# A change to a kernel

A Trainium2 kernel in raw Bass. Each change is traced through the code before it is run; then its result is given, and at the end why.

## The inputs

From the reference program:

~~~python
D_MODEL = 1024
BATCH = 1
SEQ = 1024
DEPTH = 1
BRANCH_WIDTH = D_MODEL // 2
HEAD_DIM = 64
N_BRANCH = 4
CONV_WIDTH_A = BRANCH_WIDTH
CONV_K = 3
NSA_HEADS = BRANCH_WIDTH // HEAD_DIM
NSA_KV_GROUPS = 2
NSA_REP = NSA_HEADS // NSA_KV_GROUPS
NSA_WIDTH = NSA_HEADS * HEAD_DIM
KV_WIDTH = NSA_KV_GROUPS * HEAD_DIM
CMP_BLOCK = 32
CMP_STRIDE = 16
SLC_BLOCK = 64
SLC_TOPN = 16
WIN = 512
Q_BLOCK = 128
NEG = -1e30
FORCE = 1e6
POOL_WINDOWS = (2, 4, 8, 16)
POOL_GROUPS = len(POOL_WINDOWS)
POOL_GROUP_DIM = BRANCH_WIDTH // POOL_GROUPS
POOL_WIDTH = BRANCH_WIDTH
SGU_CHUNK = 128
SGU_GROUPS = 4
SGU_WIDTH = BRANCH_WIDTH
SGU_GROUP_DIM = SGU_WIDTH // SGU_GROUPS
D_FF = 2816
FF_CONV_K = 3
RMS_EPS = 1e-6
IN_SPLITS = (CONV_WIDTH_A, CONV_WIDTH_A, CONV_WIDTH_A, NSA_WIDTH, 6 * KV_WIDTH, 3 * NSA_HEADS,
             POOL_WIDTH, 2 * SGU_WIDTH, N_BRANCH * D_MODEL)
N_IN = sum(IN_SPLITS)
kernel_name = 'hybrid_gated_parallel_mixer'
_drawn_inputs = setup_inputs
def setup_inputs(seed: int = 0) -> dict:
    key = jax.random.key(seed)
    k = jax.random.split(key, 20)
    f32 = jnp.float32
    nrm = lambda kk, shape: jax.random.normal(kk, shape, f32)
    L = DEPTH
    return {
        'x': nrm(k[0], (BATCH, SEQ, D_MODEL)),
        'norm1_g': 1.0 + 0.1 * nrm(k[1], (L, D_MODEL)),
        'w_in': nrm(k[2], (L, D_MODEL, N_IN)) * D_MODEL ** -0.5,
        'conv_a_w': nrm(k[3], (L, CONV_K, CONV_WIDTH_A)) * CONV_K ** -0.5,
        'qk_norm_g': 1.0 + 0.1 * nrm(k[4], (L, 4, HEAD_DIM)),
        'cmp_pe': 0.5 * nrm(k[5], (L, 2, CMP_BLOCK, HEAD_DIM)),
        'cmp_w1': nrm(k[6], (L, 2, CMP_BLOCK * HEAD_DIM, HEAD_DIM)) * (CMP_BLOCK * HEAD_DIM) ** -0.5,
        'cmp_w2': nrm(k[7], (L, 2, HEAD_DIM, HEAD_DIM)) * HEAD_DIM ** -0.5,
        'pool_w': nrm(k[8], (L, POOL_GROUPS, POOL_GROUP_DIM, POOL_GROUP_DIM)) * POOL_GROUP_DIM ** -0.5,
        'pool_scale': 1.0 + 0.1 * nrm(k[9], (L, POOL_WIDTH)),
        'sgu_norm_g': 1.0 + 0.1 * nrm(k[10], (L, SGU_WIDTH)),
        'sgu_w': nrm(k[11], (L, SGU_GROUPS, SGU_CHUNK, SGU_CHUNK)) * SGU_CHUNK ** -0.5,
        'sgu_b': 1.0 + 0.1 * nrm(k[12], (L, SGU_GROUPS, SGU_CHUNK)),
        'w_branch': nrm(k[13], (L, N_BRANCH, BRANCH_WIDTH, D_MODEL)) * BRANCH_WIDTH ** -0.5,
        'w_o': nrm(k[14], (L, D_MODEL, D_MODEL)) * D_MODEL ** -0.5,
        'norm2_g': 1.0 + 0.1 * nrm(k[15], (L, D_MODEL)),
        'w_up': nrm(k[16], (L, D_MODEL, 2 * D_FF)) * D_MODEL ** -0.5,
        'conv_ff_w': nrm(k[17], (L, FF_CONV_K, D_FF)) * FF_CONV_K ** -0.5,
        'w_down': nrm(k[18], (L, D_FF, D_MODEL)) * D_FF ** -0.5,
    }
def setup_inputs(seed=0):
    import zlib
    import numpy as np
    out = dict(_drawn_inputs(seed))
    spreads = {}
    factors = {'qk_norm_g': 8.0, 'sgu_norm_g': 2.76}
    for name, (base, spread) in spreads.items():
        noise = np.random.default_rng([zlib.crc32(name.encode()), seed]).standard_normal(out[name].shape)
        drawn = base * np.exp(spread * noise) if base else spread * noise
        out[name] = __import__('jax').numpy.asarray(drawn.astype(out[name].dtype))
    for name, factor in factors.items():
        out[name] = (out[name] * factor).astype(out[name].dtype)
    return out
~~~

## The kernel

This version passes the check below. Parts that the changes do not touch are left out, as marked.

~~~python
from contextlib import ExitStack
import numpy as np
import concourse.bass as bass
from concourse import mybir
ALU = mybir.AluOpType
ACT = mybir.ActivationFunctionType
F32 = mybir.dt.float32
F32R = mybir.dt.float32r
BF16 = mybir.dt.bfloat16
AX = mybir.AxisListType.X
P = 128
S = 1024
DM = 1024
BW = 512
HD = 64
GROUPS = 2
REP = 4
N_BRANCH = 4
CMP_STRIDE = 16
CMP_BLOCK = 32
WIN = 512
# ... lines 22 to 25 left out
TT = S // P
KT = DM // P
BK = BW // P
FT = D_FF // P
HALF = 512
NCMP = (S - CMP_BLOCK) // CMP_STRIDE + 1
CW = NCMP + 1
# ... lines 33 to 38 left out
COL_POOL = COL_GATE + 3 * GROUPS * REP
COL_SGU = COL_POOL + BW
COL_MERGE = COL_SGU + 2 * BW
QW = REP * HD
# ... lines 43 to 49 stand in the diff
CHAN = C_PS + BK
SBUF_BASE = 16512
KB = 1024
class Chain:
    def __init__(self, eng, sem):
        self.eng, self.sem, self.n, self.base, self.at = eng, sem, 0, 0, 0
    def enter(self, i, per_turn):
        self.base, self.at, self.per_turn = i * per_turn, self.n, per_turn
    def leave(self, turns):
        assert self.n - self.at == self.per_turn, (self.n - self.at, self.per_turn)
        self.n, self.base = self.at + turns * self.per_turn, 0
# ... lines 61 to 63 left out
    def wait(self):
        self.eng.wait_ge(self.sem, self.base + self.n)
    def link(self, ins):
        self.mark(ins)
        self.wait()
# ... lines 69 to 72 left out
def after(eng, semaphore, base, n):
    if n > 0:
        eng.wait_ge(semaphore, base + n)
def attention_tasks():
    tasks = []
    for i in range(TT):
        first = max(0, i - WIN // P)
        tasks.append((i, "slc", 0, (i + 1) * P, i + 1))
# ... lines 81 to 107 stand in the diff
        def sem(name):
            return ctx.enter_context(nc.semaphore(name))
        actT_h = place("actT_h", 0, [P, KT, S], F32R)
        actT_l = place("actT_l", 32, [P, KT, S], F32R)
        outb_h = place("outb_h", 64, [P, BK, S], F32R)
        outb_l = place("outb_l", 80, [P, BK, S], F32R)
        x_in = place("x_in", 64, [P, TT, DM], F32)
        w1 = place("w1", 72, [P, 2, L16, HD], F32)
        kcT = place("kcT", 88, [P, 2, S], F32)
# ... lines 117 to 137 stand in the diff
        ckd = place("ckd", 187.5, [CW, 2, 2, HD], F32)
        ring_h = place("ring_h", 104, [P, 2, 1024], F32R)
        ring_l = place("ring_l", 112, [P, 2, 1024], F32R)
        merged = place("merged", 120, [P, KT, S], F32)
        x2 = place("x2", 120, [P, TT, DM], F32)
        sig = place("sig", 152, [P, 2, S], F32)
        conv_c = place("conv_c", 160, [P, 2, S], F32)
# ... lines 145 to 182 left out
        def small(name, shape, dt=F32):
            n = int(np.prod(shape[1:])) * (2 if dt == BF16 else 4)
            t = place(name, cur[0], shape, dt)
            cur[0] += -(-n // 32) * 32 / KB
            assert cur[0] <= 207.8, cur[0]
            return t
        ident = small("ident", [P, P])
        identb = small("identb", [P, P], BF16)
        tri = small("tri", [P, P], BF16)
        wstart = small("wstart", [P, P], BF16)
        cmask = small("cmask", [P, TT, CW], BF16)
        gains = small("gains", [P, 4, HD])
        chan = small("chan", [P, CHAN])
        graw = small("graw", [P, KT, GW])
        glog = small("glog", [P, TT, GW])
        any31 = small("any31", [P, 1])
        ssq = small("ssq", [P, TT])
        xa = small("xa", [P, 2, 4])
        qa = small("qa", [P, 6])
# ... lines 202 to 217 stand in the diff
        pe_rows = place("pe_rows", 187.5, [2 * L16, P], F32)
        bank = ctx.enter_context(nc.psum_tensor("bank", [P, 8, HALF], F32))
        flat = bank[:, :, :].rearrange("p b n -> p (b n)")
        x_loaded = [sem(f"x_loaded{t}") for t in range(TT)]
        const_loaded = sem("const_loaded")
# ... lines 223 to 244 left out
        qkh_done = sem("qkh_done")
# ... lines 246 to 249 left out
        c_pe = sem("c_pe")
        c_act = sem("c_act")
# ... lines 252 to 266 stand in the diff
        ph_done = sem("ph_done")
        pl_done = sem("pl_done")
# ... lines 269 to 315 left out
        passed = sem("passed")
# ... lines 317 to 418 left out
        def _(pool):
            nc.gpsimd.memset(ident[:, :], 0.0).then_inc(consts_made, 1)
            nc.gpsimd.memset(tri[:, :], 0.0).then_inc(consts_made, 1)
            nc.gpsimd.memset(wstart[:, :], 0.0).then_inc(consts_made, 1)
            nc.gpsimd.memset(cmask[:, :, :], 0.0).then_inc(consts_made, 1)
            nc.gpsimd.memset(any31[:, :], 1.0).then_inc(consts_made, 1)
            nc.gpsimd.memset(zc[:, :], 0.0).then_inc(consts_made, 1)
            pool.wait_ge(consts_made, 6)
            nc.gpsimd.affine_select(out=ident[:, :], in_=ident[:, :], compare_op=ALU.not_equal, fill=1.0,
                                    base=0, pattern=[[-1, P]], channel_multiplier=1).then_inc(consts_made, 1)
            nc.gpsimd.affine_select(out=tri[:, :], in_=tri[:, :], compare_op=ALU.is_ge, fill=NEG,
                                    base=0, pattern=[[-1, P]], channel_multiplier=1).then_inc(consts_made, 1)
            nc.gpsimd.affine_select(out=wstart[:, :], in_=wstart[:, :], compare_op=ALU.is_gt, fill=NEG,
                                    base=0, pattern=[[1, P]], channel_multiplier=-1).then_inc(consts_made, 1)
            nc.gpsimd.affine_select(out=cmask[:, :, :], in_=cmask[:, :, :], compare_op=ALU.is_ge, fill=NEG,
                                    base=1 - CMP_BLOCK, pattern=[[P, TT], [-CMP_STRIDE, CW]],
                                    channel_multiplier=1).then_inc(consts_made, 1)
            nc.gpsimd.affine_select(out=any31[:, :], in_=any31[:, :], compare_op=ALU.is_ge, fill=0.0,
                                    base=1 - CMP_BLOCK, pattern=[[0, 1]], channel_multiplier=1).then_inc(consts_made, 1)
# ... lines 438 to 449 stand in the diff
            pool.wait_ge(v_mm, TT)
            pool.dma_start(sgu_g[:, :], sgu_norm_g[0].partition_broadcast(P)).then_inc(sguc_loaded, 16)
# ... lines 452 to 455 left out
            nc.gpsimd.affine_select(out=sgu_w32[:, :, :], in_=sgu_w32[:, :, :], compare_op=ALU.is_ge, fill=0.0,
                                    base=0, pattern=[[0, BK], [-1, P]], channel_multiplier=1).then_inc(sguw_masked, 1)
        @block.scalar
        def _(act):
            for t in range(TT + 2):
                if t < TT:
                    act.wait_ge(x_loaded[t], 16)
                    nc.scalar.activation(junk[:, :], x_in[:, t, :], ACT.Square,
                                         accum_out=ssq[:, t:t + 1]).then_inc(sq_done, 1)
# ... lines 465 to 476 left out
            with act.Fori(0, GROUPS) as g:
# ... lines 478 to 492 left out
                for t in range(TT + 1):
                    if t < TT:
# ... lines 495 to 497 left out
                        nc.scalar.activation(proj[:, t % 2, QW:PW], bank[:, 2 * (t % 2) + 1, 0:PW - QW],
                                             ACT.Copy).then_inc(pcopy_done, 1)
                    if t >= 1:
                        evacuate_transposes(t - 1)
                    if t < TT:
# ... lines 503 to 506 left out
                        d = dup[:, t % 2, :, :]
                        nc.scalar.activation(d[:, 0:REP, 0:HD].bitcast(F32R), qkn[:, 0:REP, :], ACT.Copy)
                        kd = d[:, 4:8, :].rearrange("p (t a) (u d) -> p t a u d", a=2, u=2)
                        for ty in range(2):
                            nc.scalar.activation(kd[:, ty, 0, :, :].bitcast(F32R),
                                                 qkn[:, 4 + ty, :].unsqueeze(1).broadcast_to([P, 2, HD]), ACT.Copy)
# ... lines 513 to 519 stand in the diff
                    ins = nc.scalar.activation(h1[:, j, 0:NCMP], bank[0:HD, 7, j * HD:j * HD + NCMP], ACT.Silu,
                                               bias=cbias[:, j:j + 1])
                ins.then_inc(c_act, 1)
                act.wait_ge(c_dve, g * 3 + 2)
                nc.scalar.activation(qr[0:NCMP, 0:1], qa[0:NCMP, 0:1], ACT.Sqrt).then_inc(c_act, 1)
                act.wait_ge(c_pe, g * 3 + 3)
                nc.scalar.activation(kcAB[:, :, 0:NCMP], bank[:, 4, 0:2 * CW].rearrange("p (a n) -> p a n", a=2)[:, :, 0:NCMP],
# ... lines 527 to 559 stand in the diff
                nc.scalar.activation(dst, src, ACT.Copy).then_inc(ph_done, 1)
            def high_ring(turn, per, m, c, slot):
                act.wait_ge(piece_loaded[slot], turn * (per // 2 * 16) + (m // 2 * 16 + 16))
                act.wait_ge(mm_done, turn * per + (c + 1))
                nc.scalar.activation(ring_h[:, slot, :], raw[:, slot, :], ACT.Copy).then_inc(ph_done, 1)
            def merge(b, turn, m0, c0, t0, last=False):
                for a in range(2):
                    for p in (2 * a, 2 * a + 1):
                        if not (last and p == 3):
                            high_ring(turn, 4, m0 + p + 1, c0 + p + 1, (p + 1) % 2)
                        if p == 2 * a:
                            act.wait_ge(mm_done, turn * 4 + (2 + c0 + p + 1))
                            act.wait_ge(acc_done, turn * 2 + (t0 + a + 1))
                            nc.scalar.activation(sig[:, a, :], flat[:, p * 1024:(p + 1) * 1024], ACT.Sigmoid).then_inc(sig_done, 1)
# ... lines 574 to 686 left out
        def _(dve):
# ... lines 688 to 703 left out
            for t in range(TT + 2):
                if t < TT:
                    dve.wait_ge(sq_done, t + 1)
                    xs = xa[:, t % 2, :]
                    nc.vector.tensor_scalar(xs[:, 0:1], ssq[:, t:t + 1], 1.0 / DM, EPS, ALU.mult, ALU.add).then_inc(xa_done, 1)
# ... lines 709 to 712 left out
                if 1 <= t <= TT:
# ... lines 714 to 717 left out
                    src = bank[:, 2 * b:2 * b + 2, :].rearrange("p b (k n) -> p (b k) n", n=P)
                    nc.vector.tensor_tensor(xv[:, b, :, :], src, chan[:, C_G1:C_G1 + KT].unsqueeze(2).broadcast_to([P, KT, P]),
                                            ALU.mult).then_inc(xv_done, 1)
                if t >= 2:
                    b = (t - 2) % 2
                    dve.wait_ge(xh_done, t - 1)
                    cols = slice((t - 2) * P, (t - 1) * P)
                    nc.vector.tensor_tensor(actT_l[:, :, cols], xv[:, b, :, :], actT_h[:, :, cols].bitcast(F32),
                                            ALU.subtract).then_inc(xl_done, 1)
# ... lines 727 to 734 stand in the diff
                    dve.wait_ge(wph_done, g * SPLITS + c + 1)
                    nc.vector.tensor_tensor(wp_piece(wp_l, c), raw_piece(c), wp_piece(wp_h, c).bitcast(F32),
                                            ALU.subtract).then_inc(wpl_done, 1)
                for t in range(TT + 1):
                    if t < TT:
# ... lines 740 to 742 left out
                        kv = pr[:, QW:QW + 6 * HD].rearrange("p (t d) -> p t d", d=HD)
                        k = kv[:, 2:6:2, :]
                        nc.vector.tensor_copy(glog[:, t, :], pr[:, QW + 6 * HD:PW]).then_inc(glog_done, 1)
# ... lines 746 to 750 left out
                        nc.vector.tensor_scalar(qa[:, :], qt[:, :], 1.0 / HD, EPS, ALU.mult, ALU.add).then_inc(qa_done, 1)
# ... lines 752 to 755 left out
                    if t < TT:
# ... lines 757 to 759 left out
                        nc.vector.tensor_tensor(qkn[:, 0:4, :], qkn[:, 0:4, :], gains[:, 0:1, :].broadcast_to([P, 4, HD]), ALU.mult)
                        nc.vector.tensor_tensor(qkn[:, 4:6, :], qkn[:, 4:6, :], gains[:, 2:4, :], ALU.mult).then_inc(qn_done, 1)
                        dve.wait_ge(qkh_done, g * TT + t + 1)
                        d = dup[:, t % 2, :, :]
                        nc.vector.tensor_tensor(d[:, 0:REP, HD:P], qkn[:, 0:4, :], d[:, 0:REP, 0:HD], ALU.subtract)
                        kd = d[:, 4:8, :].rearrange("p (t a) (u d) -> p t a u d", a=2, u=2)
# ... lines 766 to 781 stand in the diff
                ch.link(nc.vector.tensor_scalar(ck[0:NCMP, :], ck[0:NCMP, :], qy[0:NCMP, 0:1], None, ALU.mult))
                ch.link(nc.vector.tensor_tensor(ck[0:NCMP, :], ck[0:NCMP, :], gains[0:NCMP, 1, :], ALU.mult))
# ... lines 784 to 825 stand in the diff
                nc.vector.tensor_tensor(dst, src, hi.bitcast(F32), ALU.subtract).then_inc(pl_done, 1)
            def low_ring(turn, m, slot):
                low(turn, 4, m, ring_l[:, slot, :], raw[:, slot, :], ring_h[:, slot, :])
            def merge(b, turn, m0, c0, t0, last=False):
                for a in range(2):
# ... lines 831 to 842 left out
                    else:
                        nc.vector.tensor_tensor(dst, dst, sig[:, a, :], ALU.add).then_inc(acc_done, 1)
# ... lines 845 to 1038 left out
        def _(pe):
# ... lines 1040 to 1053 left out
            with pe.Fori(0, GROUPS) as g:
# ... lines 1055 to 1093 left out
                pe.sem_inc(passed, 1)
# ... lines 1095 to 1099 left out
                pe.sem_inc(passed, 1)
                for a in range(2):
                    ins = nc.tensor.transpose(bank[:, 4, a * CW:a * CW + NCMP],
# ... lines 1103 to 1177 stand in the diff
                    cols = slice(h * HALF, (h + 1) * HALF)
                    for k in range(k_tiles):
                        o = bank[:, out_bank + h, :]
# ... lines 1181 to 1319 left out
def kernel(**inputs):
# ... lines 1321 to 1324 left out
    for name in _INS:
        a = np.ascontiguousarray(inputs[name])
        arrays[f"in_{name}"] = a
        args.append(nc.dram_tensor(f"in_{name}", a.shape, mybir.dt.from_np(a.dtype), kind="ExternalInput").ap())
    args.append(nc.dram_tensor("out_0", (1, S, DM), F32, kind="ExternalOutput").ap())
    build(nc, *args)
    return run(nc, [arrays], core_ids=[0]).results[0]["out_0"]
~~~

## The check

Each version is built for the chip and then run in the instruction-level simulator with its race detector on. The run must end, and the outputs must be finite and agree with the reference within bounds. A version can fail by a data race, a semaphore race, a deadlock, NaN or inf, wrong values, a read of memory that it has not written, or a refusal by the build. The simulator fills memory that was never written with NaN and refuses most reads of bytes that still belong to an earlier tile. The race detector takes semaphore waits and drains, with what follows from them, as order. Queue order serves between TensorE's matmuls and transposes, except in the row-tile case below; on another engine it does not order a compute instruction's write after an earlier compute instruction's read, whatever the distance. It also counts as data races, when nothing orders them, two engines on one PSUM bank and 32-partition quadrant, reads included; two matmuls from different row tiles of one tiling mode into one bank and quadrant; and two Pool instructions in which different Q7 cores both read or both write the same 16 partitions, the cores being counted from each operand's start partition. A wait on an engine's compute instruction covers its earlier compute instructions. Most reads of SBUF or PSUM bytes last written under another tensor's name are refused, padding included.

## Change 1, to the kernel above

~~~diff
--- before.py
+++ after.py
@@ -43,7 +43,7 @@
 GW = 3 * REP
 PW = QW + 6 * HD + GW
 SPLITS = 7
-CHAIN_TURN = 8 * TT + 11 + 3 * TT + 1
+CHAIN_TURN = 8 * TT + 11 + 2 * 3 * TT + 1
 C_G1, C_G2, C_CA = 0, KT, 2 * KT
 C_CF = C_CA + 3 * BK
 C_PS = C_CF + 3 * FT
@@ -81,27 +81,55 @@
         tasks.append((i, "win", first * P, (i + 1 - first) * P, i + 1 - first))
         tasks.append((i, "cmp", 0, CW, 1))
     return tasks
-def attention_steps():
-    tasks = attention_tasks()
-    unit_of, u = [], 0
-    for t in tasks:
-        unit_of.append(u)
-        u += t[4]
-    steps = []
-    for n in range(len(tasks) + 2):
-        old = n - 2
-        units = list(range(tasks[old][4])) if old >= 0 else []
-        share = -(-len(units) // REP)
-        for r in range(REP):
-            mine = units[r * share:(r + 1) * share] if n < len(tasks) else (units if r == 0 else [])
-            if n < len(tasks) or mine:
-                steps.append((n, r, [(old, j) for j in mine]))
-    return tasks, steps, unit_of, u
+def attention_pieces(keys):
+    pieces = []
+    for c in range(0, keys, HALF):
+        w = min(HALF, keys - c)
+        heads = min(REP, HALF // w)
+        heads = REP if heads == REP else 2 if heads >= 2 else 1
+        pieces += [(r, heads, c, w) for r in range(0, REP, heads)]
+    return pieces
+LEAD = 5
+RING = 4
+def attention_slots(tasks):
+    units = [(n, j) for n, t in enumerate(tasks) for j in range(t[4])]
+    pieces = [(n,) + p for n, t in enumerate(tasks) for p in attention_pieces(t[3])]
+    first_unit = [units.index((n, 0)) for n in range(len(tasks))]
+    last_unit = [first_unit[n] + tasks[n][4] - 1 for n in range(len(tasks))]
+    slots, at = [], 0
+    for u in range(len(units) + 6):
+        slot = dict(pieces=[], unit=None, values=None, turn=None, sum=None, final=None, evacuate=None)
+        while at < len(pieces) and (at <= u + LEAD or first_unit[pieces[at][0]] <= u + 3):
+            slot["pieces"].append((at,) + pieces[at])
+            at += 1
+        if u < len(units):
+            slot["unit"] = (u,) + units[u]
+        if 2 <= u < len(units) + 2:
+            slot["values"] = (u - 2,) + units[u - 2]
+        for n, last in enumerate(last_unit):
+            if last + 2 == u:
+                slot["evacuate"] = n
+            if last + 3 == u:
+                slot["turn"] = n
+            if last + 4 == u and n % 3 == 2:
+                slot["sum"] = n // 3
+            if last + 5 == u and n % 3 == 2:
+                slot["final"] = n // 3
+        slots.append(slot)
+    assert at == len(pieces)
+    return slots, last_unit, len(units), len(pieces)
 def build(nc, x, norm1_g, w_in, conv_a_w, qk_norm_g, cmp_pe, cmp_w1, cmp_w2, pool_w, pool_scale,
           sgu_norm_g, sgu_w, sgu_b, w_branch, w_o, norm2_g, w_up, conv_ff_w, w_down, out):
-    tasks, steps, unit_of, UNITS = attention_steps()
+    tasks = attention_tasks()
+    slots, last_unit, UNITS, PIECES = attention_slots(tasks)
     NT = len(tasks)
-    SS = NT * REP
+    piece_end = [0] * NT
+    for slot in slots:
+        for at, n, *_ in slot["pieces"]:
+            piece_end[n] = at + 1
+    wide = [n for n, t in enumerate(tasks) if t[3] > HALF]
+    both_at, BOTH = {n: k for k, n in enumerate(wide)}, len(wide)
+    BRANCH = {"cmp": 0, "slc": 1, "win": 2}
     with ExitStack() as ctx:
         def place(name, at_kb, shape, dt):
             return nc.alloc_sbuf_tensor_at(name, shape, dt, offset=SBUF_BASE + int(at_kb * KB))
@@ -117,21 +145,23 @@
         raw = place("raw", 96, [P, 2, 1024], F32)
         wp_h = place("wp_h", 104, [P, KT, PW], F32R)
         wp_l = place("wp_l", 104 + KT * PW * 4 / KB, [P, KT, PW], F32R)
-        p_slc = place("p_slc", 104, [P, REP, S], F32)
-        p_win = place("p_win", 120, [P, REP, 640], F32)
-        p_cmp = place("p_cmp", 130, [P, REP, CW], F32)
-        pT_h = place("pT_h", 131, [P, 2, HALF], F32R)
-        pT_l = place("pT_l", 135, [P, 2, HALF], F32R)
+        pT = place("pT", 104, [P, RING, HALF], F32)
+        pT_h = place("pT_h", 112, [P, RING, HALF], F32R)
+        pT_l = place("pT_l", 120, [P, RING, HALF], F32R)
+        shift = place("shift", 128, [P, 4, REP, P], F32R)
+        oT = place("oT", 136, [HD + 1, 2, HALF], F32)
+        o_gated = place("o_gated", 140.5, [P, 4, REP * HD], F32)
         qT = place("qT", 146, [P, REP, S], F32R)
         kAB = place("kAB", 162, [P, 4, S], F32R)
-        v_h = place("v_h", 178, [P, 2, TT, HD], F32R)
-        v_l = place("v_l", 182, [P, 2, TT, HD], F32R)
+        v_h = place("v_h", 178, [P, 2, TT, HD + 1], F32R)
+        v_l = place("v_l", 182.0625, [P, 2, TT, HD + 1], F32R)
         xn = place("xn", 146, [P, 2, DM], F32)
         xv = place("xv", 154, [P, 2, KT, P], F32)
         junk = place("junk", 162, [P, DM], F32)
-        proj = place("proj", 186, [P, 2, PW], F32)
-        dup = place("dup", 186 + 5.125, [P, 2, 10, P], F32)
-        qkn = place("qkn", 186 + 15.125, [P, 6, HD], F32)
+        proj = place("proj", 186.125, [P, 2, PW], F32)
+        dup = place("dup", 191.25, [P, 2, 10, P], F32)
+        qkn = place("qkn", 201.25, [P, 6, HD], F32)
+        ones = place("ones", 189, [P, P], F32R)
         h1 = place("h1", 186, [HD, 2, CW], F32)
         ck = place("ck", 187, [CW, HD], F32)
         ck2 = place("ck2", 187.25, [CW, HD], F32)
@@ -202,16 +232,15 @@
         qr = small("qr", [P, 6])
         qy = small("qy", [P, 6])
         qt = small("qt", [P, 6])
-        nmx = small("nmx", [P, 8])
-        den = small("den", [P, 3, REP])
-        wgt = small("wgt", [P, 3, REP])
+        nmx = small("nmx", [P, 4, 2, REP])
+        wgt = small("wgt", [P, REP])
         wtmp = small("wtmp", [P, REP])
         peT = small("peT", [P, 2, L16])
         cbias = small("cbias", [HD, 2])
-        kcAB = place("kcAB", 139.5, [P, 2, CW], F32R)
+        kcAB = place("kcAB", 140, [P, 2, CW], F32R)
         va = place("va", 202.25, [P, 4, TT], F32)
-        vc_h = place("vc_h", 144.875, [CW, HD], F32R)
-        vc_l = place("vc_l", 145.125, [CW, HD], F32R)
+        vc_h = place("vc_h", 144.75, [CW, HD + 1], F32R)
+        vc_l = place("vc_l", 145.03125, [CW, HD + 1], F32R)
         w2 = place("w2", 145.375, [HD, 2, HD], F32)
         zc = place("zc", 186, [P, 2 * CW], F32)
         chan_rows = place("chan_rows", 187, [CHAN, P], F32)
@@ -252,15 +281,21 @@
         c_dve = sem("c_dve")
         glog_done = sem("glog_done")
         gate_done = sem("gate_done")
+        rows_done = sem("rows_done")
+        max_done = sem("max_done")
+        both_done = sem("both_done")
+        shift_done = sem("shift_done")
         s_done = sem("s_done")
-        nmx_done = sem("nmx_done")
         exp_done = sem("exp_done")
-        wgt_done = sem("wgt_done")
-        scaled = sem("scaled")
-        t_done = sem("t_done")
         pth_done = sem("pth_done")
         ptl_done = sem("ptl_done")
         pv_done = sem("pv_done")
+        evac_done = sem("evac_done")
+        turned = sem("turned")
+        gated = sem("gated")
+        summed = sem("summed")
+        pool_chain = sem("pool_chain")
+        final_done = sem("final_done")
         oh_done = sem("oh_done")
         ol_done = sem("ol_done")
         piece_loaded = [sem("piece_loaded0"), sem("piece_loaded1")]
@@ -438,12 +473,24 @@
             pool.wait_ge(consts_made, 11)
             nc.gpsimd.tensor_copy(identb[:, :], ident[:, :]).then_inc(consts_made, 1)
             with pool.Fori(0, GROUPS) as g:
-                for n, (i, kind, k0, keys, blocks) in enumerate(tasks):
-                    pool.wait_ge(wgt_done, g * NT + n + 1)
-                    pool.sem_inc(passed, 1)
-                    for r in range(REP):
-                        p = {"slc": p_slc, "win": p_win, "cmp": p_cmp}[kind][:, r, 0:keys]
-                        nc.gpsimd.tensor_scalar(p, p, wgt[:, n % 3, r:r + 1], None, ALU.mult).then_inc(scaled, 1)
+                for slot in slots:
+                    for at, n, r0, heads, c, w in slot["pieces"]:
+                        if at + 1 == piece_end[n]:
+                            pool.wait_ge(max_done, g * PIECES + piece_end[n])
+                            if tasks[n][3] > HALF:
+                                pool.wait_ge(both_done, g * BOTH + both_at[n] + 1)
+                            if n >= 4:
+                                pool.wait_ge(s_done, g * UNITS + last_unit[n - 4] + 1)
+                            nc.gpsimd.tensor_tensor(shift[:, n % 4, :, :], ident[:, :].unsqueeze(1).broadcast_to([P, REP, P]),
+                                                    nmx[:, n % 4, 0, :].unsqueeze(2).broadcast_to([P, REP, P]),
+                                                    ALU.mult).then_inc(shift_done, 1)
+                    if slot["sum"] is not None:
+                        i = slot["sum"]
+                        pool.wait_ge(gated, g * NT + 3 * i + 3)
+                        o = [o_gated[:, (3 * i + b) % 4, :] for b in range(3)]
+                        nc.gpsimd.tensor_tensor(o[0], o[0], o[1], ALU.add).then_inc(pool_chain, 1)
+                        pool.wait_ge(pool_chain, g * TT + i + 1)
+                        nc.gpsimd.tensor_tensor(o[0], o[0], o[2], ALU.add).then_inc(summed, 1)
             pool.wait_ge(mm_done, 2 + CHUNK["pool"])
             nc.gpsimd.iota(pool_t16[:, :], pattern=[[1, 16]], base=1, channel_multiplier=0,
                            allow_small_or_imprecise_dtypes=True).then_inc(iota_done, 1)
@@ -513,7 +560,7 @@
                         pv = proj[:, t % 2, QW:QW + 6 * HD].rearrange("p (t d) -> p t d", d=HD)
                         cd = d[:, 8:10, :].rearrange("p t (u d) -> p t u d", u=2)
                         nc.scalar.activation(cd, pv[:, 0:2, :].unsqueeze(2).broadcast_to([P, 2, 2, HD]), ACT.Copy)
-                        nc.scalar.activation(v_h[:, :, t, :], pv[:, 3:6:2, :], ACT.Copy).then_inc(qkh_done, 1)
+                        nc.scalar.activation(v_h[:, :, t, 0:HD], pv[:, 3:6:2, :], ACT.Copy).then_inc(qkh_done, 1)
                 act.wait_ge(c_dve, g * 3 + 1)
                 act.wait_ge(c_pe, g * 3 + 1)
                 for j in range(2):
@@ -527,33 +574,26 @@
                                      ACT.Copy).then_inc(c_act, 1)
                 act.wait_ge(glog_done, g * TT + TT)
                 nc.scalar.activation(glog[:, :, :], glog[:, :, :], ACT.Sigmoid).then_inc(gate_done, 1)
-                def high_part(u, old, j):
-                    act.wait_ge(t_done, g * UNITS + u + 1)
-                    after(act, pv_done, g * UNITS, u - 1)
-                    nr = CW if tasks[old][1] == "cmp" else P
-                    nc.scalar.activation(pT_h[0:nr, u % 2, :], bank[0:nr, 4 + u % 2, :], ACT.Copy).then_inc(pth_done, 1)
-                u = 0
-                for n, r, units in steps:
-                    if n < NT:
-                        i, kind, k0, keys, blocks = tasks[n]
-                        s = n * REP + r
-                        act.wait_ge(nmx_done, g * SS + s + 1)
-                        if r == 0 and n >= 3:
-                            act.wait_ge(t_done, g * UNITS + unit_of[n - 3] + tasks[n - 3][4])
-                        p = {"slc": p_slc, "win": p_win, "cmp": p_cmp}[kind][:, r, 0:keys]
-                        nc.scalar.activation(p, flat[:, (s % 2) * 1024:(s % 2) * 1024 + keys], ACT.Exp,
-                                             bias=nmx[:, s % 8:s % 8 + 1], accum_out=den[:, n % 3, r:r + 1]).then_inc(exp_done, 1)
-                    for old, j in units:
-                        high_part(u, old, j)
-                        u += 1
-                        if tasks[old][1] == "cmp":
-                            i = tasks[old][0]
-                            act.wait_ge(pv_done, g * UNITS + u)
-                            for par in range(2):
-                                src = bank[0:HD, 6 + i % 2, :].rearrange("p (a b n) -> p a b n", a=2, b=2)[:, :, par, :]
-                                ins = nc.scalar.activation(outb_h[par * HD:(par + 1) * HD, bass.ds(g * 2, 2), i * P:(i + 1) * P],
-                                                           src, ACT.Copy)
-                            ins.then_inc(oh_done, 1)
+                for slot in slots:
+                    if slot["unit"]:
+                        u, n, j = slot["unit"]
+                        nr = CW if tasks[n][1] == "cmp" else P
+                        act.wait_ge(s_done, g * UNITS + u + 1)
+                        after(act, ptl_done, g * UNITS, u - RING + 1)
+                        nc.scalar.activation(pT[0:nr, u % RING, :], bank[0:nr, 3 + u % 2, :], ACT.Exp).then_inc(exp_done, 1)
+                        act.wait_ge(exp_done, g * UNITS + u + 1)
+                        after(act, pv_done, g * UNITS, u - RING + 1)
+                        nc.scalar.activation(pT_h[0:nr, u % RING, :], pT[0:nr, u % RING, :], ACT.Copy).then_inc(pth_done, 1)
+                    if slot["evacuate"] is not None:
+                        n = slot["evacuate"]
+                        act.wait_ge(pv_done, g * UNITS + last_unit[n] + 1)
+                        after(act, turned, g * NT, n - 1)
+                        nc.scalar.activation(oT[:, n % 2, :], bank[0:HD + 1, 5 + n % 2, :], ACT.Copy).then_inc(evac_done, 1)
+                    if slot["final"] is not None:
+                        i = slot["final"]
+                        act.wait_ge(final_done, g * TT + i + 1)
+                        nc.scalar.activation(outb_h[:, bass.ds(g * 2, 2), i * P:(i + 1) * P],
+                                             bank[:, 2, 0:2 * P].rearrange("p (b n) -> p b n", b=2), ACT.Copy).then_inc(oh_done, 1)
                 act.wait_ge(pv_done, g * UNITS + UNITS)
             def high(m, slot, dst, src):
                 act.wait_ge(piece_loaded[slot], (m // 2) * 16 + 16 if isinstance(m, int) else m)
@@ -727,8 +767,13 @@
             dve.wait_ge(const2_loaded, 32)
             ch.link(nc.vector.tensor_scalar(gains[:, 0, :], gains[:, 0, :], HD ** -0.5, None, ALU.mult))
             dve.wait_ge(consts_made, 6)
-            ch.link(nc.vector.tensor_copy(vc_h[:, :], zc[0:CW, 0:HD]))
-            ch.link(nc.vector.tensor_copy(vc_l[:, :], zc[0:CW, 0:HD]))
+            ch.link(nc.vector.tensor_copy(vc_h[:, 0:HD], zc[0:CW, 0:HD]))
+            ch.link(nc.vector.tensor_copy(vc_l[:, :], zc[0:CW, 0:HD + 1]))
+            ch.link(nc.vector.tensor_scalar(vc_h[:, HD:HD + 1], zc[0:CW, 0:1], 1.0, None, ALU.add))
+            for a, one in ((v_h, 1.0), (v_l, 0.0)):
+                ch.link(nc.vector.tensor_scalar(a[:, :, :, HD:HD + 1],
+                                                zc[:, 0:2 * TT].rearrange("p (a t) -> p a t", a=2).unsqueeze(3),
+                                                one, None, ALU.add))
             with dve.Fori(0, GROUPS) as g:
                 ch.enter(g, CHAIN_TURN)
                 for c in range(SPLITS):
@@ -766,16 +811,17 @@
                         for ty in range(2):
                             nc.vector.tensor_tensor(kd[:, ty, 1, :, :], qkn[:, 4 + ty, :].unsqueeze(1).broadcast_to([P, 2, HD]),
                                                     kd[:, ty, 0, :, :], ALU.subtract)
-                        nc.vector.tensor_tensor(v_l[:, :, t, :], kv[:, 3:6:2, :], v_h[:, :, t, :].bitcast(F32),
+                        nc.vector.tensor_tensor(v_l[:, :, t, 0:HD], kv[:, 3:6:2, :], v_h[:, :, t, 0:HD].bitcast(F32),
                                                 ALU.subtract).then_inc(qkl_done, 1)
                 dve.wait_ge(c_pe, g * 3 + 1)
                 nc.vector.tensor_copy(cbias[:, :], bank[0:HD, 7, 128:256:64]).then_inc(c_dve, 1)
                 nc.vector.tensor_scalar(kcAB[:, :, NCMP:CW], ident[:, 0:2].unsqueeze(2), 0.0, None, ALU.mult)
+                nc.vector.tensor_scalar(ones[:, :], ident[:, :], 0.0, 1.0, ALU.mult, ALU.add)
                 dve.wait_ge(c_pe, g * 3 + 2)
                 ch.link(nc.vector.tensor_copy(ck[0:NCMP, :], bank[0:NCMP, 7, 256:256 + HD]))
-                nc.vector.tensor_copy(vc_h[0:NCMP, :], bank[0:NCMP, 7, 320:320 + HD])
+                nc.vector.tensor_copy(vc_h[0:NCMP, 0:HD], bank[0:NCMP, 7, 320:320 + HD])
                 ch.link(nc.vector.tensor_tensor(ck2[0:NCMP, :], ck[0:NCMP, :], ck[0:NCMP, :], ALU.mult))
-                nc.vector.tensor_tensor(vc_l[0:NCMP, :], bank[0:NCMP, 7, 320:320 + HD], vc_h[0:NCMP, :].bitcast(F32), ALU.subtract)
+                nc.vector.tensor_tensor(vc_l[0:NCMP, 0:HD], bank[0:NCMP, 7, 320:320 + HD], vc_h[0:NCMP, 0:HD].bitcast(F32), ALU.subtract)
                 ch.link(nc.vector.tensor_reduce(qt[0:NCMP, 0:1], ck2[0:NCMP, :], AX, ALU.add))
                 nc.vector.tensor_scalar(qa[0:NCMP, 0:1], qt[0:NCMP, 0:1], 1.0 / HD, EPS, ALU.mult, ALU.add).then_inc(c_dve, 1)
                 inverse_root(qa[0:NCMP, 0:1], qr[0:NCMP, 0:1], qy[0:NCMP, 0:1], qt[0:NCMP, 0:1], 1, c_act, g * 3 + 2)
@@ -784,42 +830,48 @@
                 twice = ck[0:NCMP, :].unsqueeze(1).broadcast_to([NCMP, 2, HD])
                 ch.link(nc.vector.tensor_copy(ckd[0:NCMP, 0, :, :].bitcast(F32R), twice))
                 nc.vector.tensor_tensor(ckd[0:NCMP, 1, :, :], twice, ckd[0:NCMP, 0, :, :], ALU.subtract).then_inc(c_dve, 1)
-                def weights_of(n):
-                    i, kind = tasks[n][0:2]
-                    br = ("cmp", "slc", "win").index(kind)
-                    dve.wait_ge(exp_done, g * SS + n * REP + REP)
-                    ch.link(nc.vector.reciprocal(wtmp[:, :], den[:, n % 3, :]))
-                    gate = glog[:, i, :].rearrange("p (r b) -> p r b", b=3)[:, :, br]
-                    if kind == "cmp" and i == 0:
-                        ch.link(nc.vector.tensor_scalar(wtmp[:, :], wtmp[:, :], any31[:, 0:1], None, ALU.mult))
-                    nc.vector.tensor_tensor(wgt[:, n % 3, :], wtmp[:, :], gate, ALU.mult).then_inc(wgt_done, 1)
                 dve.wait_ge(gate_done, g + 1)
-                u = 0
-                for n, r, units in steps:
-                    if n < NT:
-                        i, kind, k0, keys, blocks = tasks[n]
-                        s = n * REP + r
-                        dve.wait_ge(s_done, g * SS + s + 1)
-                        nc.vector.tensor_reduce(nmx[:, s % 8:s % 8 + 1], flat[:, (s % 2) * 1024:(s % 2) * 1024 + keys],
-                                                AX, ALU.max, negate=True).then_inc(nmx_done, 1)
-                    if r == 0 and 1 <= n <= NT:
-                        weights_of(n - 1)
-                    for old, j in units:
-                        dve.wait_ge(pth_done, g * UNITS + u + 1)
-                        nr = CW if tasks[old][1] == "cmp" else P
-                        nc.vector.tensor_tensor(pT_l[0:nr, u % 2, :], bank[0:nr, 4 + u % 2, :],
-                                                pT_h[0:nr, u % 2, :].bitcast(F32), ALU.subtract).then_inc(ptl_done, 1)
-                        u += 1
-                        if tasks[old][1] == "cmp":
-                            i = tasks[old][0]
-                            dve.wait_ge(oh_done, g * TT + i + 1)
-                            for par in range(2):
-                                src = bank[0:HD, 6 + i % 2, :].rearrange("p (a b n) -> p a b n", a=2, b=2)[:, :, par, :]
-                                rows = slice(par * HD, (par + 1) * HD)
-                                ins = nc.vector.tensor_tensor(outb_l[rows, bass.ds(g * 2, 2), i * P:(i + 1) * P], src,
-                                                              outb_h[rows, bass.ds(g * 2, 2), i * P:(i + 1) * P].bitcast(F32),
-                                                              ALU.subtract)
-                            ins.then_inc(ol_done, 1)
+                def low_part(u, n, j):
+                    dve.wait_ge(pth_done, g * UNITS + u + 1)
+                    nr = CW if tasks[n][1] == "cmp" else P
+                    nc.vector.tensor_tensor(pT_l[0:nr, u % RING, :], pT[0:nr, u % RING, :],
+                                            pT_h[0:nr, u % RING, :].bitcast(F32), ALU.subtract).then_inc(ptl_done, 1)
+                last = None
+                for slot in slots:
+                    for at, n, r0, heads, c, w in slot["pieces"]:
+                        dve.wait_ge(rows_done, g * PIECES + at + 1)
+                        if n >= 4:
+                            after(dve, shift_done, g * NT, n - 3)
+                        nc.vector.tensor_reduce(nmx[:, n % 4, c // HALF, r0:r0 + heads],
+                                                bank[:, at % 2, 0:heads * w].rearrange("p (r n) -> p r n", r=heads),
+                                                AX, ALU.max, negate=True).then_inc(max_done, 1)
+                        if at + 1 == piece_end[n] and n in wide:
+                            dve.wait_ge(max_done, g * PIECES + at + 1)
+                            nc.vector.tensor_tensor(nmx[:, n % 4, 0, :], nmx[:, n % 4, 0, :], nmx[:, n % 4, 1, :],
+                                                    ALU.min).then_inc(both_done, 1)
+                    if last:
+                        low_part(*last)
+                    last = slot["unit"]
+                    if slot["turn"] is not None:
+                        n = slot["turn"]
+                        i, kind = tasks[n][0:2]
+                        dve.wait_ge(turned, g * NT + n + 1)
+                        o = bank[:, 7, 0:REP * (HD + 1)].rearrange("p (r d) -> p r d", r=REP)
+                        ch.link(nc.vector.reciprocal(wtmp[:, :], o[:, :, HD:HD + 1].rearrange("p r d -> p (r d)")))
+                        if kind == "cmp" and i == 0:
+                            ch.link(nc.vector.tensor_scalar(wtmp[:, :], wtmp[:, :], any31[:, 0:1], None, ALU.mult))
+                        gate = glog[:, i, :].rearrange("p (r b) -> p r b", b=3)[:, :, BRANCH[kind]]
+                        ch.link(nc.vector.tensor_tensor(wgt[:, :], wtmp[:, :], gate, ALU.mult))
+                        if n >= 4:
+                            dve.wait_ge(final_done, g * TT + (n - 4) // 3 + 1)
+                        nc.vector.tensor_tensor(o_gated[:, n % 4, :].rearrange("p (r d) -> p r d", r=REP), o[:, :, 0:HD],
+                                                wgt[:, :].unsqueeze(2).broadcast_to([P, REP, HD]), ALU.mult).then_inc(gated, 1)
+                    if slot["final"] is not None:
+                        i = slot["final"]
+                        dve.wait_ge(oh_done, g * TT + i + 1)
+                        o = [a[:, bass.ds(g * 2, 2), i * P:(i + 1) * P] for a in (outb_h, outb_l)]
+                        nc.vector.tensor_tensor(o[1], bank[:, 2, 0:2 * P].rearrange("p (b n) -> p b n", b=2),
+                                                o[0].bitcast(F32), ALU.subtract).then_inc(ol_done, 1)
                 ch.leave(GROUPS)
             def low(turn, per, m, dst, src, hi):
                 dve.wait_ge(ph_done, turn * per + (m + 1))
@@ -1103,75 +1155,85 @@
                                               ckd[0:NCMP, a, :, :].rearrange("n u d -> n (u d)"), ident[0:NCMP, 0:NCMP])
                 ins.then_inc(c_pe, 1)
                 pe.wait_ge(c_act, g * 3 + 3)
-                def scores(n, r):
+                def rows(at, n, r0, heads, c, w):
                     i, kind, k0, keys, blocks = tasks[n]
-                    s = n * REP + r
-                    after(pe, exp_done, g * SS, s - 1)
-                    qrow = qT[:, r, i * P:(i + 1) * P]
-                    base = (s % 2) * 1024
-                    for c in range(0, keys, HALF):
-                        w = min(HALF, keys - c)
-                        o = flat[:, base + c:base + c + w]
-                        if kind == "cmp":
-                            kh, kl = kcAB[:, 0, :], kcAB[:, 1, :]
-                        else:
-                            ty = 0 if kind == "slc" else 1
-                            kh, kl = (kAB[:, 2 * ty + a, k0 + c:k0 + c + w] for a in range(2))
-                        masks = []
-                        if kind == "cmp":
-                            masks.append((0, CW, cmask[:, i, :]))
-                        else:
-                            if kind == "win" and i >= WIN // P and c == 0:
-                                masks.append((0, P, wstart[:, :]))
-                            if c + w == keys:
-                                masks.append((w - P, P, tri[:, :]))
-                        nc.tensor.matmul(o, qrow, kh, start=True, stop=False)
-                        ins = nc.tensor.matmul(o, qrow, kl, start=False, stop=not masks)
-                        for m, (at, mw, mask) in enumerate(masks):
-                            ins = nc.tensor.matmul(flat[:, base + c + at:base + c + at + mw], identb[:, :], mask,
-                                                   start=False, stop=m == len(masks) - 1)
-                    ins.then_inc(s_done, 1)
-                def turn(u, old, j):
-                    kind = tasks[old][1]
-                    after(pe, ptl_done, g * UNITS, u - 1)
+                    after(pe, max_done, g * PIECES, at - 1)
+                    masks = []
+                    if kind == "cmp":
+                        masks.append((0, CW, cmask[:, i, :]))
+                    else:
+                        if kind == "win" and i >= WIN // P and c == 0:
+                            masks.append((0, P, wstart[:, :]))
+                        if c + w == keys:
+                            masks.append((w - P, P, tri[:, :]))
+                    for r in range(heads):
+                        o = bank[:, at % 2, r * w:(r + 1) * w]
+                        kh = kcAB[:, 0, :] if kind == "cmp" else kAB[:, 2 * (kind == "win"), k0 + c:k0 + c + w]
+                        ins = nc.tensor.matmul(o, qT[:, r0 + r, i * P:(i + 1) * P], kh, start=True, stop=not masks)
+                        for m, (a, mw, mask) in enumerate(masks):
+                            ins = nc.tensor.matmul(o[:, a:a + mw], identb[:, :], mask, start=False, stop=m == len(masks) - 1)
+                    ins.then_inc(rows_done, 1)
+                def scores(u, n, j):
+                    i, kind, k0, keys, blocks = tasks[n]
                     if j == 0:
-                        pe.wait_ge(scaled, g * SS + old * REP + REP)
+                        pe.wait_ge(shift_done, g * NT + n + 1)
+                    after(pe, exp_done, g * UNITS, u - 1)
+                    q = qT[:, :, i * P:(i + 1) * P]
+                    if kind == "cmp":
+                        pe.sem_inc(passed, 1)
+                        nr, kh, kl, mask = CW, kcAB[:, 0, :], kcAB[:, 1, :], cmask[:, i, :]
+                    else:
+                        nr, at = P, k0 + j * P
+                        kh, kl = (kAB[:, 2 * (kind == "win") + a, at:at + P] for a in range(2))
+                        mask = tri[:, :] if j == blocks - 1 else None
+                        if kind == "win" and i >= WIN // P and j == 0:
+                            mask = wstart[:, :]
+                    o = bank[0:nr, 3 + u % 2, :]
+                    nc.tensor.matmul(o, kh, q, start=True, stop=False)
+                    nc.tensor.matmul(o, kl, q, start=False, stop=False)
+                    if mask is not None:
+                        nc.tensor.matmul(o, mask, identb[:, :].unsqueeze(1).broadcast_to([P, REP, P]), start=False, stop=False)
+                    nc.tensor.matmul(o, ones[:, 0:nr], shift[:, n % 4, :, :], start=False, stop=True).then_inc(s_done, 1)
+                def values(u, n, j):
+                    i, kind, k0, keys, blocks = tasks[n]
+                    pe.wait_ge(ptl_done, g * UNITS + u + 1)
+                    if j == 0:
+                        after(pe, evac_done, g * NT, n - 1)
                     pe.sem_inc(passed, 1)
-                    nr = CW if kind == "cmp" else P
-                    p = {"slc": p_slc, "win": p_win, "cmp": p_cmp}[kind]
-                    for r in range(REP):
-                        ins = nc.tensor.transpose(bank[0:nr, 4 + u % 2, r * P:(r + 1) * P],
-                                                  p[:, r, j * P:j * P + nr], ident[:, :])
-                    ins.then_inc(t_done, 1)
-                def values(u, old, j):
-                    i, kind, k0, keys, blocks = tasks[old]
-                    pe.wait_ge(ptl_done, g * UNITS + u + 1)
-                    if kind == "slc" and j == 0:
-                        after(pe, ol_done, g * TT, i - 1)
                     if kind == "cmp":
                         nr, vh, vl = CW, vc_h[:, :], vc_l[:, :]
-                        pe.sem_inc(passed, 1)
                     else:
                         ty = 0 if kind == "slc" else 1
                         nr, vh, vl = P, v_h[:, ty, k0 // P + j, :], v_l[:, ty, k0 // P + j, :]
-                    o = bank[0:HD, 6 + i % 2, :]
-                    nc.tensor.matmul(o, vh, pT_h[0:nr, u % 2, :], start=kind == "slc" and j == 0, stop=False)
-                    nc.tensor.matmul(o, vh, pT_l[0:nr, u % 2, :], start=False, stop=False)
-                    nc.tensor.matmul(o, vl, pT_h[0:nr, u % 2, :], start=False, stop=kind == "cmp").then_inc(pv_done, 1)
-                u, waiting = 0, None
-                for n, r, units in steps:
-                    if n < NT:
-                        scores(n, r)
-                    for old, j in units:
-                        turn(u, old, j)
-                        if waiting:
-                            values(*waiting)
-                        waiting = (u, old, j)
-                        if tasks[old][1] == "cmp":
-                            values(*waiting)
-                            waiting = None
-                        u += 1
-                pe.wait_ge(exp_done, g * SS + SS)
+                    o = bank[0:HD + 1, 5 + n % 2, :]
+                    nc.tensor.matmul(o, vh, pT_h[0:nr, u % RING, :], start=j == 0, stop=False)
+                    nc.tensor.matmul(o, vh, pT_l[0:nr, u % RING, :], start=False, stop=False)
+                    nc.tensor.matmul(o, vl, pT_h[0:nr, u % RING, :], start=False, stop=j == blocks - 1).then_inc(pv_done, 1)
+                for slot in slots:
+                    for piece in slot["pieces"]:
+                        rows(*piece)
+                    if slot["unit"]:
+                        scores(*slot["unit"])
+                    if slot["values"]:
+                        values(*slot["values"])
+                    if slot["turn"] is not None:
+                        n = slot["turn"]
+                        pe.wait_ge(evac_done, g * NT + n + 1)
+                        after(pe, gated, g * NT, n)
+                        pe.sem_inc(passed, 1)
+                        for r in range(REP):
+                            ins = nc.tensor.transpose(bank[:, 7, r * (HD + 1):(r + 1) * (HD + 1)],
+                                                      oT[:, n % 2, r * P:(r + 1) * P], ident[0:HD + 1, 0:HD + 1])
+                        ins.then_inc(turned, 1)
+                    if slot["final"] is not None:
+                        i = slot["final"]
+                        pe.wait_ge(summed, g * TT + i + 1)
+                        after(pe, ol_done, g * TT, i)
+                        for b in range(2):
+                            ins = nc.tensor.transpose(bank[:, 2, b * P:(b + 1) * P],
+                                                      o_gated[:, 3 * i % 4, b * P:(b + 1) * P], ident[:, :])
+                        ins.then_inc(final_done, 1)
+                pe.wait_ge(exp_done, g * UNITS + UNITS)
                 pe.wait_ge(ol_done, g * TT + TT)
             def product(k_tiles, wh, wl, ah, al, out_bank):
                 for h in range(2):
~~~

### Trace

1. The diff, in order.
 - `CHAIN_TURN`: the per-task chain links go from 3·TT+1 to 2·3·TT+1.
 - `attention_steps` becomes `attention_pieces` and `attention_slots`, with LEAD 5 and RING 4.
 - SBUF placements: new `pT`, `shift`, `oT`, `o_gated`, `ones`. `v_h`, `v_l`, `vc_h` and `vc_l` widen to HD+1 columns. `proj`, `dup`, `qkn` and `kcAB` move.
 - `nmx` is reshaped, `den` is dropped and `wgt` shrinks. Semaphores are replaced.
 - Pool now builds `shift` and sums the branches. ACT takes exp from banks 3 and 4 and evacuates banks 5, 6 and 2.
 - DVE fills the extra columns and `ones`, takes maxima from banks 0 and 1, forms low parts and gates bank 7. PE gets `rows`, `scores`, `values`, turn and final.

2. Chain count. In the task loop each turn links the reciprocal and the `wgt` product, and links `any31` once, for cmp at i=0. With 24 tasks that makes 2·24+1 = 49, and 2·3·8+1 = 49. The added `ones` write inside the loop is not a link. The new pre-loop links come before `ch.enter`. The assertion holds.

3. Slots, first trips. Tasks 0, 1 and 2 have one unit and one piece each. Task 3 (256 keys) has units 3 and 4 and two pieces, and task 4 likewise. Slot 0 issues pieces 0 to 5, that is tasks 0 to 3 and half of task 4; slot 1 issues piece 6. Could Pool's wait at n=4 on `s_done` >= last_unit[0]+1 = 1 stall? PE scores unit 0 in slot 0 once `shift_done` reaches 1, which Pool gives before it reaches task 4. DVE's wait before reducing task 4 is `shift_done` >= 1, also met. `rows` waits on `max_done` >= at-1, two pieces back, and DVE reaches that after work of earlier slots only. No cycle appears.

4. Gated buffer reuse. `o_gated[:, n % 4]` at n=4 waits for `final_done` >= 1. Task 2 ends at unit 2, so that final is in slot 7; task 4 ends at unit 6, so its turn is in slot 9. At n=7 the wait is for 2. Pool's second addition waits on `pool_chain`. This closes.

5. PSUM banks. Rows use 0 and 1, final 2, scores 3 and 4, values 5 and 6, turn 7. Reuse waits are `max_done` (at-1), `ol_done` (i), `exp_done` (u-1), `evac_done` (n-1) and `gated` (n). Each covers the last reader of the bank, so PE's reuse meets no reader there.

6. Numbers. A fully masked cmp row at i=0 has maximum -1e30 as rounded to bf16. Adding the shift through the ones matmul gives 0, exp gives 1, and `any31` zeroes the weight. The shift is common to numerator and denominator, so its F32R rounding cancels. No NaN arises here.

7. Placements from 104 KB. `pT` 104–112, `pT_h` 112–120, `pT_l` 120–128, `shift` 128–136, `oT` 136–140, `kcAB` 140–140.5, `o_gated` 140.5–144.5. `wp_l` ends at 104+40.75 = 144.75, where `vc_h` begins. `vc_h` ends 260 bytes later, before `vc_l` at 145.03125, which itself ends before `w2` at 145.375. These are disjoint where they must be.

8. Placements from 178 KB. `v_h` is 2·8·65·4 = 4160 bytes, 178 to 182.0625 KB. `v_l` runs from 182.0625 to 186.125 KB, and `proj` now starts there. Which other tensors begin at 186? `zc` does, and so does the unchanged line `h1 = place("h1", 186, [HD, 2, CW], F32)`. In bytes from SBUF_BASE, `v_l` is 186432 to 190592 and `h1` starts at 190464. They share 128 bytes on partitions 0 to 63.

9. Does the `zc` overlap bite? The `v_l` column write reads `zc[:, 0:16]`. Its last element, number 1039, lies at byte 4156, which is 124 bytes into `zc`, column 31. Neither that instruction nor any later printed line reads column 31 of `zc`. Earlier reads up to column 64 are closed by `ch.link`. This overlap is harmless as printed.

10. Does the `h1` overlap bite? The shared bytes are `v_l` elements 1008 to 1039. Row (a=1, t=7) starts at element 15·65 = 975, so these are its columns 33 to 64. DVE writes columns 0 to 63 of that row at t=7, incrementing `qkl_done`, and column 64 is set before the loop.
 Only afterwards does DVE increment `c_dve` with `cbias`. ACT waits `c_dve, g * 3 + 1` and writes `h1[:, j, 0:NCMP]` with Silu. At j=0 that covers bytes 190464 to 190716 on partitions 0 to 63, so all 128 shared bytes are overwritten under the name `h1`. No later printed line rewrites that `v_l` row before attention.

11. Is that row read? For win at i=7, `first` = 3, k0 = 384 and blocks = 5, so j=4 takes `v_l[:, 1, 7, :]`, with k0 // P + j = 7. `values` feeds all 128 partitions and 65 columns of it as the stationary operand `vl`. Half its partitions hold `h1` values in columns 33 to 64, including the denominator column. The check refuses most reads of bytes last written under another tensor's name, and this read in group 0, by a plain matmul, is one of them.

12. Is it a race instead? The `h1` write follows the `v_l` write through `c_dve`. PE's read follows `h1` through `c_act`, since `pe.wait_ge(c_act, g * 3 + 3)` precedes all scores. All accesses are ordered, so only the stale owner remains.

13. `ones` at 189 lies inside `proj`. DVE writes it after `c_pe` g·3+1, and ACT's last `proj` reads are closed by `qkh_done`. PE's reads follow through `c_dve` and `c_act`. The next turn's `proj` copies follow `pv_done`, which covers the earlier matmuls. This closes.

14. Weighing. The slots, chains and banks stand up on the printed lines. The placement of `v_l` over `h1` is certain on every schedule, and it is met at the last win block of group 0. The run is expected to stop on a read of bytes that belong to another tensor; were that read let through, the values would be wrong.

Verdict before the run: it reads memory that it has not written, or goes out of bounds (chance of passing: 5 in 100).

### Result

The version read memory that it had not written, or went out of bounds.

~~~text
RuntimeError: Attempt to read data for sbuf tensor v_l_68 (id: 25) accessed memory that's potentially conflicting with
  - h1_76 (line 135, 
~~~

## Trying a fix

Steps 8, 10 and 11 already found this fault. The message's `v_l_68` is read while bytes belong to `h1_76`; its tail is cut. Widened `v_l` ends at 186.125 KB and `h1` still starts at 186, so `h1` must start later, below `ck` at 187.

~~~diff
--- before.py
+++ after.py
@@ -163,5 +163,5 @@
         qkn = place("qkn", 201.25, [P, 6, HD], F32)
         ones = place("ones", 189, [P, P], F32R)
-        h1 = place("h1", 186, [HD, 2, CW], F32)
+        h1 = place("h1", 186.25, [HD, 2, CW], F32)
         ck = place("ck", 187, [CW, HD], F32)
         ck2 = place("ck2", 187.25, [CW, HD], F32)
~~~

`h1` takes 2·64·4 = 512 bytes, so it runs from 186.25 to 186.75 KB, clear of `v_l` and of `ck`. It still lies inside `proj`, whose readers finish before the `c_dve` wait. `zc` stays at 186: its column 31 is overwritten by `v_l`, but printed code does not read it afterwards. The remaining risk is a race or a numeric miss that the stopped run hid in group 1 or in later left-out phases. Chance of passing: 80 in 100.

The patched version passed the check.

The pass confirms that `h1` at 186.25 KB cures the fault. The patch adds no ordering and keeps the whole change. "`h1` must start later" is too strong: any region free at that time would serve. `zc` at 186 still shares 128 bytes with `v_l`, harmless to the printed reads; whether a left-out line reads `zc` later is not shown. The patched version was not run on a chip.

## Why change 1 failed

The rule that decides the case is the check's: most reads of bytes last written under another tensor's name are refused, and this matmul's read of `v_l` is one of them. ACT's Silu is the last writer of the shared bytes before the win read.

Before the change `v_l` was 4096 bytes at 182 KB and ended exactly where `h1` begins.

A chip would be harmed too: by the code's addresses, Silu outputs replace low parts of V and the zeros that are the low part of the ones column, which forms the denominator. How large the error would be was not run.

The trace in hindsight. Steps 8, 10 and 11 decided it and hold: the shared bytes, the Silu write that follows the fill, and the win read. The result bears out a stale owner rather than a race, as step 12 argued. Step 9's overlap with `zc` is still there in the patched version and did not stop it. Step 3 is wrong in one detail: DVE reaches the maximum that `rows` waits for after earlier pieces of the same slot too, not after work of earlier slots only. In slot 0, piece 5 waits for the maxima of pieces 0 to 3. Its finding of no cycle is not touched. Step 13 leans on waits that are partly in left-out lines. The pass of the patched version shows that the slot schedule, chain count and bank waits of steps 2 to 5 get through the simulator; it settles nothing about a chip.

To carry over. When a change widens a tensor placed at a fixed offset, recompute its end in bytes and compare it with every tensor whose bytes it now reaches and that is used while it is live, including those whose placement lines the change leaves alone, then check which of the two is written last before the read.
